# A change to a kernel

A Trainium2 kernel in Tile. Each change is traced through the code before it is run; then its result is given, and at the end why.

## The inputs

From the reference program:

~~~python
D_MODEL = 1024
BATCH = 1
SEQ = 256
DEPTH = 2
DEC_BATCH = 8
DEC_SEQ = 8
PAST_LEN = 2048
PAGE_SIZE = 128
N_MIXERS = 2
N_LAYERS_A = (DEPTH + 1) // 2
N_LAYERS_B = DEPTH // 2
EPS = 1e-6
D_A = 2 * D_MODEL
G_A = 8
DG_A = D_A // G_A
CHUNK_A = 128
H_B = 8
DK_B = D_MODEL // 8
DV_B = 2 * D_MODEL // H_B
D_B = H_B * DV_B
QK_B = 2 * H_B * DK_B
PROJ_B = QK_B + 2 * D_B + 2 * H_B
CONV_B = 4
CHUNK_B = 64
F_BIAS_INIT = 3.0
D_FF = 2816
CONV_F = 3
kernel_name = "hybrid_gmlp_mlstm_convffn_step"
_drawn_inputs = setup_inputs
def setup_inputs(seed: int = 0) -> dict:
    key = jax.random.key(seed)
    ks = jax.random.split(key, 32)
    def nrm(k, shape, scale):
        return jax.random.normal(k, shape, jnp.float32) * scale
    return {
        "x_prompt": nrm(ks[0], (BATCH, SEQ, D_MODEL), 1.0),
        "x_sample": nrm(ks[1], (DEC_BATCH, DEC_SEQ, D_MODEL), 1.0),
        "state_mlstm_C": nrm(ks[2], (N_LAYERS_B, DEC_BATCH, H_B, DK_B, DV_B), 0.1),
        "state_mlstm_n": nrm(ks[3], (N_LAYERS_B, DEC_BATCH, H_B, DK_B), 0.5),
        "state_mlstm_m": nrm(ks[4], (N_LAYERS_B, DEC_BATCH, H_B), 1.0),
        "state_mlstm_conv": nrm(ks[5], (N_LAYERS_B, DEC_BATCH, CONV_B - 1, QK_B), 1.0),
        "state_ffn_conv": nrm(ks[6], (DEPTH, DEC_BATCH, CONV_F - 1, D_FF), 1.0),
        "norm_mix_g": 1.0 + nrm(ks[7], (DEPTH, D_MODEL), 0.02),
        "norm_ffn_g": 1.0 + nrm(ks[8], (DEPTH, D_MODEL), 0.02),
        "final_norm_g": 1.0 + nrm(ks[9], (D_MODEL,), 0.02),
        "a_w_in": nrm(ks[10], (N_LAYERS_A, D_MODEL, 2 * D_A), D_MODEL ** -0.5),
        "a_ln_g": 1.0 + nrm(ks[11], (N_LAYERS_A, D_A), 0.02),
        "a_ln_b": nrm(ks[12], (N_LAYERS_A, D_A), 0.02),
        "a_w_s": nrm(ks[13], (N_LAYERS_A, G_A, CHUNK_A, CHUNK_A), CHUNK_A ** -0.5),
        "a_b_s": 1.0 + nrm(ks[14], (N_LAYERS_A, G_A, CHUNK_A), 0.1),
        "a_w_out": nrm(ks[15], (N_LAYERS_A, D_A, D_MODEL), D_A ** -0.5),
        "b_w_in": nrm(ks[16], (N_LAYERS_B, D_MODEL, PROJ_B), D_MODEL ** -0.5),
        "b_conv_w": nrm(ks[17], (N_LAYERS_B, CONV_B, QK_B), CONV_B ** -0.5),
        "b_conv_b": nrm(ks[18], (N_LAYERS_B, QK_B), 0.02),
        "b_bias_i": nrm(ks[19], (N_LAYERS_B, H_B), 0.1),
        "b_bias_f": F_BIAS_INIT + nrm(ks[20], (N_LAYERS_B, H_B), 0.5),
        "b_gn_g": 1.0 + nrm(ks[21], (N_LAYERS_B, D_B), 0.02),
        "b_w_out": nrm(ks[22], (N_LAYERS_B, D_B, D_MODEL), D_B ** -0.5),
        "f_w_up": nrm(ks[23], (DEPTH, D_MODEL, 2 * D_FF), D_MODEL ** -0.5),
        "f_conv_w": nrm(ks[24], (DEPTH, CONV_F, D_FF), CONV_F ** -0.5),
        "f_conv_b": nrm(ks[25], (DEPTH, D_FF), 0.02),
        "f_w_down": nrm(ks[26], (DEPTH, D_FF, D_MODEL), D_FF ** -0.5),
    }
def setup_inputs(seed=0):
    import zlib
    import numpy as np
    out = dict(_drawn_inputs(seed))
    spreads = {}
    factors = {'final_norm_g': 2.845, 'a_ln_g': 2.909, 'a_ln_b': 2.906, 'b_gn_g': 6.943, 'f_conv_b': 3.72}
    for name, (base, spread) in spreads.items():
        noise = np.random.default_rng([zlib.crc32(name.encode()), seed]).standard_normal(out[name].shape)
        drawn = base * np.exp(spread * noise) if base else spread * noise
        out[name] = __import__('jax').numpy.asarray(drawn.astype(out[name].dtype))
    for name, factor in factors.items():
        out[name] = (out[name] * factor).astype(out[name].dtype)
    return out
~~~

## The kernel

This version passes the check below. Parts that the changes do not touch are left out, as marked.

~~~python
from contextlib import ExitStack, contextmanager
import numpy as np
import concourse.bass as bass
import concourse.bacc as bacc
import concourse.tile as tile
from concourse import mybir
from concourse.bass_utils import run_bass_kernel_spmd
F32 = mybir.dt.float32
F32R = mybir.dt.float32r
I32 = mybir.dt.int32
AF = mybir.ActivationFunctionType
ALU = mybir.AluOpType
MULT, ADD, SUB, MAX = ALU.mult, ALU.add, ALU.subtract, ALU.max
P = 128
EPS = 1e-6
TINY = 1e-37
TP = 256
NB, NS = 8, 8
T = TP + NB * NS
D = 1024
KD = D // P
DA = 2048
KA = DA // P
NH = 8
DK = 128
DV = 256
DFF = 2816
KF = DFF // P
CW = DV + 2
V_MIX, V_FFN, V_FIN, V_GN, V_LG, V_LB, V_CB, V_FB, V_FW, V_CW = 0, 16, 32, 40, 56, 72, 88, 104, 148, 280
NVEC = V_CW + 64
class Net:
    def __init__(self, nc, tc, I, O):
        self.nc, self.tc, self.I, self.O = nc, tc, I, O
    def pin(self, ins):
        self.tc.keep_in_program_order(ins)
    def mm(self, out, lhsT, rhs, start, stop):
        self.pin(self.nc.tensor.matmul(out, lhsT, rhs, start=start, stop=stop))
    def tr(self, out, in_, ident):
        self.pin(self.nc.tensor.transpose(out, in_, ident))
    def tr_some(self, out, in_, ident):
        self.pin(self.nc.tensor.matmul(out, in_, ident, start=True, stop=True, is_transpose=True))
    def mm3(self, out, ah, al, bh, bl, start, stop):
        self.mm(out, ah, bh, start, False)
        self.mm(out, ah, bl, False, False)
        self.mm(out, al, bh, False, stop)
    def weights(self):
        I = self.I
        q = []
        def add(w, b, *groups, k0=0):
            for kn in groups:
                q.append((w, b, k0, kn))
                k0 += kn
# ... lines 54 to 62 left out
        def ffn(l):
            for b in range(2 * KF):
                add(I["f_up"][l], b, 8)
            k0 = 0
            for b in range(KD - 2 * l):
                add(I["f_dn"][l], b, 8, 7, 7)
                if l and b in self.KEEP:
                    add(I["f_dnl"], 0, self.KEEP[b], k0=k0)
                    k0 += self.KEEP[b]
            if l:
# ... lines 73 to 87 stand in the diff
        ffn(1)
        self.wq = q
# ... lines 90 to 98 stand in the diff
        if k0 == 0:
            return cut(self.xx, 0), cut(self.xx, 1024)
        if k0 == 4:
            return cut(self.xx, 2048), cut(self.xl, 0)
        return cut(self.xl, 1024), cut(self.xl, 1536)
    def prefetch(self, n, m):
        nc = self.nc
        while len(self.loaded) < min(n, len(self.wq)):
            w, b, k0, kn = self.wq[len(self.loaded)]
# ... lines 108 to 126 left out
                wh = self.wsp.tile([P, 8, P], F32R, tag="wh", name="wh")
                wl = self.wsp.tile([P, 8, P], F32R, tag="wl", name="wl")
# ... lines 129 to 141 left out
    def behind_split(self):
        with self.tc.issue_after(self.last_split.ins), self.tc.issue_after(self.last_low.ins):
            yield
    def take(self):
        i = self.used
        self.prefetch(i + 1 + self.AHEAD, i + 1 + self.SPLIT_AHEAD)
        self.used += 1
        wl = self.halved[i]
        self.halved[i] = None
        return wl, self.wq[i][3]
    def chunk(self, ps, rhs, first, last):
        (wh, wl), kn = self.take()
        self.rows(ps, wh, wl, kn, rhs, first, last)
    def rows(self, ps, wh, wl, kn, rhs, first, last):
        for k in range(kn):
            xh, xl = rhs(k)
# ... lines 158 to 160 left out
    def block(self, kt, rhs, ps=None):
        if ps is None:
            ps = self.psm.tile([P, 512], F32, tag="pm", name="pm")
        done = 0
        while done < kt:
            kn = self.wq[self.used][3]
            self.chunk(ps, lambda k: rhs(done + k), done == 0, done + kn == kt)
            done += kn
        return ps
# ... lines 170 to 188 left out
    def spread(x):
        return x.rearrange("p (g d s) -> p g d s", g=4, d=2)
    @staticmethod
    def twice(x):
        return x.rearrange("p (g s) -> p g s", g=4).unsqueeze(2).to_broadcast([P, 4, 2, 16])
    def tokens(self, a, t):
        return a[:, (0, P, T - P)[t]:(P, TP, T)[t]]
    def norm_cols(self, parts=None):
        nc = self.nc
        parts = parts or [self.acc]
        pc = self.psa.tile([P, 512], F32, tag="pa", name="pc")
        pv = pc[:, 0:6].rearrange("p (t e) -> p t e", e=2)
# ... lines 201 to 203 left out
        rc = self.tp.tile([P, 3], F32, tag="rc", name="rc", bufs=2)
        ms = self.tp.tile([P, 3], F32, tag="ms", name="ms", bufs=2)
        nc.vector.tensor_scalar(ms, pv[:, :, 0], 1.0 / D, EPS, op0=MULT, op1=ADD)
        nc.gpsimd.tensor_tensor(rc, ms, self.mhalf.to_broadcast([P, 3]), op=ALU.pow)
        self.rc = rc
    def norm_twice(self):
# ... lines 210 to 212 left out
        pc = self.psa.tile([P, 512], F32, tag="pa", name="pc2")
        self.mm(pc[:, 0:2], acc2, self.ones[:, :2], True, True)
        ms = self.tp.tile([P, 1], F32, tag="ms2", name="ms2", bufs=1)
        rc = self.tp.tile([P, 1], F32, tag="rc2", name="rc2", bufs=1)
        nc.vector.tensor_scalar(ms, pc[:, 0:1], 1.0 / D, EPS, op0=MULT, op1=ADD)
        nc.gpsimd.tensor_tensor(rc, ms, self.mhalf, op=ALU.pow)
        self.rc2 = rc
    def norm_row(self):
        nc = self.nc
        rc = self.tp.tile([P, 2, 3], F32R, tag="rc2h", name="rc_hl", bufs=1)
        self.split(rc[:, 0, :], rc[:, 1, :], self.rc)
        dg = self.tp.tile([P, 2, T], F32R, tag="dg", name="dg", bufs=1)
        rc = rc.bitcast(F32)
# ... lines 226 to 230 left out
        pb = self.psa.tile([P, 512], F32, tag="pa", name="pb")
# ... lines 232 to 242 left out
    def norm_root(self, ah, al):
        nc = self.nc
        pb = self.psa.tile([P, 512], F32, tag="pa", name="pb")
# ... lines 246 to 252 left out
        for _ in range(3):
# ... lines 254 to 258 left out
        nc, I = self.nc, self.I
# ... lines 260 to 263 left out
    def enter(self, m):
        self.norm_block(m, V_MIX)
        self.nc.gpsimd.tensor_copy(self.xx[:, m, T:], self.xl[:, m, TP:])
    def x_rhs(self, k):
        return self.xh[:, k, :], self.xl[:, k, :]
    def residual(self, m, ps):
        x = self.xT[:, m, :]
        self.nc.vector.tensor_tensor(x, ps[:, :T], x, op=ADD)
    def residual_norm(self, m, ps, gcol):
# ... lines 273 to 278 stand in the diff
    @contextmanager
    def behind(self, *done):
        with ExitStack() as held:
            for i in done:
                held.enter_context(self.tc.issue_after(i.ins))
            yield
    def layer_a(self):
        nc, tc, I, O = self.nc, self.tc, self.I, self.O
        with tc.tile_pool(name="ya", bufs=1) as yp, tc.tile_pool(name="la", bufs=1) as lp:
# ... lines 288 to 308 left out
                wh = self.wsp.tile([P, 8, P], F32R, tag="wh", name="wh")
                wl = self.wsp.tile([P, 8, P], F32R, tag="wl", name="wl")
# ... lines 311 to 313 left out
                    pr = self.psa.tile([P, 512], F32, tag="pa", name="pr")
# ... lines 315 to 319 left out
            def first_rows(k, pv, wh, wl):
                xs = self.xx[:, k, TP:TP + P]
                xh, xl = [[self.tokens(x[:, k, :], t) for t in range(2)] for x in (self.xh, self.xl)]
# ... lines 323 to 332 left out
            def columns(q, k, pv, wh, wl):
                if q == 0 and k < 2:
                    return first_rows(k, pv, wh, wl)
                xs = self.xx[:, k, TP:TP + P]
                for t in range(2):
                    xh, xl = self.tokens(self.xh[:, k, :], t), self.tokens(self.xl[:, k, :], t)
# ... lines 339 to 346 left out
            def v_gelu(q, pv):
                cs = slice(q * 512, (q + 1) * 512)
                r = slice(64, P)
                vs = lp.tile([P, 512], F32, tag="vs", name="vs", bufs=2)[r]
# ... lines 351 to 358 left out
            for q in range(4):
                pv = [self.psa.tile([P, 512], F32, tag="pa", name="pv") for _ in range(2)] + \
                    [self.psm.tile([P, 512], F32, tag="pm", name="pvs")]
# ... lines 362 to 384 left out
                waiting = pv
# ... lines 386 to 409 left out
            def mix(b):
                g = b // 2
                pm = self.psa.tile([P, 512], F32, tag="pa", name="pmix")
# ... lines 413 to 450 left out
    def ffn(self, l, gnext):
        nc, tc, I, O = self.nc, self.tc, self.I, self.O
        NPAD = 2 + TP + 10 * NB
        NC = NPAD - 2
        with tc.tile_pool(name=f"yf{l}", bufs=1) as yp, tc.tile_pool(name=f"lf{l}", bufs=1) as lp:
# ... lines 456 to 494 left out
            def blk(i, j):
                return self.block(KD, self.x_rhs, self.psa.tile([P, 512], F32, tag="pa", name="pm")
                                  if 3 <= 4 * i + j < 7 else None)
# ... lines 498 to 503 left out
                    p1 = self.psm.tile([P, 512], F32, tag="pm", name="pm")
# ... lines 505 to 519 left out
    def final(self, block, yh, yl, lp):
        nc, I, O = self.nc, self.I, self.O
        pts, rows = {}, []
# ... lines 523 to 532 left out
                pts[q] = [self.psa.tile([P, 512], F32, tag="pa", name="pyt") for _ in range(2)] + \
                    [self.psm.tile([P, 512], F32, tag="pm", name="pyt2")] if q else \
                    [self.psa.tile([P, 512], F32, tag="pa", name="pyt") for _ in range(3)]
# ... lines 536 to 548 left out
        rc = self.tp.tile([P, 3], F32, tag="rc", name="rcf", bufs=2)
# ... lines 550 to 554 left out
        def early(t):
            r, _ = span(t)
            y = lp.tile([P, D], F32, tag="yo", name="yo", bufs=3)[r]
            sq = lp.tile([P, 512], F32, tag="sq_f", name="sq_f", bufs=1)
            for q, n in ((0, 512), (1, 256)):
                z = pts[q][t][r, :n]
                nc.scalar.activation(sq[r, :n], z, AF.Square, scale=1.0 / 32, accum_out=ss[r, t, q:q + 1])
                nc.vector.tensor_tensor(y[:, 512 * q:512 * q + n], z, gB[r, 512 * q:512 * q + n], op=MULT)
            u, w = ms[r, t, 0:1], ms[r, t, 1:2]
            nc.vector.scalar_tensor_tensor(u, ss[r, t, 0:1], EPS, ss[r, t, 1:2], op0=ADD, op1=ADD)
            if t > 0:
                nc.gpsimd.tensor_tensor(w, u, self.mhalf[r], op=ALU.pow)
                nc.vector.scalar_tensor_tensor(vs[:, 0:1] if t == 2 else banks[t][:, TP - 1:TP], u, 32.0, w, op0=MULT, op1=MULT)
            ys[t] = y
        def own(k, t):
            a = banks[t][:, TP:]
            wh, wl = rows[k]
            first, last = k == 0, k == KF - 1
# ... lines 573 to 577 left out
            if t < 2:
                xh, xl = self.tokens(yh[:, k, :T], t), self.tokens(yl[:, k, :], t)
# ... lines 580 to 582 left out
            else:
                xs = yh[:, k, TP:TP + P]
# ... lines 585 to 607 left out
        banks = [self.psm.tile([P, 512], F32, tag="pm", name="py0")] + pts[1][1:]
        vs = lp.tile([P, TP + 1], F32, name="vs_f")[64:]
# ... lines 610 to 619 left out
    def layer_b(self):
        nc, tc, I, O = self.nc, self.tc, self.I, self.O
        mm, mm3 = self.mm, self.mm3
# ... lines 623 to 625 left out
        with ExitStack() as ctx:
# ... lines 627 to 632 left out
            colsT = lp.tile([P, 3, 96], F32, name="cols")
            mk = lp.tile([P, NB + 6], F32, name="mk")
            mxb = lp.tile([P, 64], F32, name="mxb")
            gm = lp.tile([P, 4, NH], F32, name="gm")
# ... lines 637 to 647 left out
            spread, twice = self.spread, self.twice
            def gates(rp):
# ... lines 650 to 663 left out
                def row(name, n=T):
                    return rp.tile([8, n], F32, name=name)
# ... lines 666 to 674 left out
                pg = self.psm.tile([P, 512], F32, tag="pm", name="pg")
# ... lines 676 to 682 left out
                p0 = self.psm.tile([P, 512], F32, tag="pm", name="pm")
# ... lines 684 to 710 left out
                nc.vector.tensor_tensor(wi[:, 64:72], m0, ML, op=SUB)
                nc.scalar.activation(Xf[:, T:392], wi, AF.Exp)
                nc.sync.dma_start(I["rows"][:, :392], Xf)
                nc.vector.tensor_scalar(gnh, self.vecs[:, V_GN:V_GN + 16], 0.5, None, op0=MULT)
                nc.vector.tensor_scalar(g[:, :TP], a[:, :TP], M[:, TP - 1:TP], None, op0=SUB)
                nc.vector.tensor_tensor(seg(g[:, TP:]), seg(a[:, TP:]), ML.unsqueeze(2).to_broadcast([8, NB, NS]), op=SUB)
                nc.scalar.activation(RS[32:40, 0:T], g, AF.Exp)
                nc.sync.dma_start(I["rows"][:, 392:], RS[32:40, TP:T])
                rows_in(0)
# ... lines 720 to 741 stand in the diff
                s = S[h]
                blk = j * NH + h
                pd = pads[(2 * h + j) % 3]
                ps_ = pd[:, 259:].rearrange("p (b e) -> p b e", e=11)
                nc.gpsimd.tensor_copy(ps_[:, :, 0:3], stt[:, blk, :].rearrange("p (b e) -> p b e", e=3))
                nc.vector.tensor_tensor(pd[:, 3:259], ps[:, :TP], self.rb[:, :TP], op=MULT)
                nc.vector.tensor_tensor(ps_[:, :, 3:11], seg(ps[:, TP:T]), seg(self.rb[:, TP:]), op=MULT)
                nc.gpsimd.tensor_copy(nst[:, blk, 0:24].rearrange("p (b e) -> p b e", e=3), ps_[:, :, 8:11])
                nc.gpsimd.tensor_copy(nst[:, blk, 24:27], pd[:, 256:259])
# ... lines 751 to 758 left out
                nc.vector.scalar_tensor_tensor(qs[:, :TP], th[:, :TP], 1.0, cv[:, :TP], op0=ADD, op1=MULT)
                tv, c_ = [x[:, 256:].rearrange("p (b e) -> p b e", e=11)[:, :, 3:11] for x in (th, cv)]
                s["conv"] = nc.vector.scalar_tensor_tensor(seg(qs[:, TP:T]), tv, 1.0, c_, op0=ADD, op1=MULT)
                nm = "kh" if j else "qh"
                n = P if j else TP
                hh = lp.tile([P, n], F32R, tag=nm, name=nm, bufs=1)
                ll = lp.tile([P, n], F32R, tag=nm + "l", name=nm + "l", bufs=1)
                if j:
                    s["ks"] = lp.tile([P, P], F32, tag="ks", name="ks", bufs=1)
# ... lines 768 to 788 stand in the diff
                    nc.scalar.copy(dec, pb[:, 384:392])
                Qd = Qz.rearrange("p (g i r) -> p g i r", g=4, i=2)[:, :, :, :NS]
                nc.vector.scalar_tensor_tensor(Qd, q[:, TP:T].rearrange("p (g i t) -> p g i t", g=4, i=2), 0.5,
                                               pb[:, T:384].rearrange("p (g i t) -> p g i t", g=4, i=2), op0=MULT, op1=MULT)
                w = hp.tile([P, 448], F32, tag="w", name="w", bufs=1)
                nc.vector.scalar_tensor_tensor(w[:, 384:], pb[:, TP:T], colsT[:, 2, h:h + 1], mxb, op0=SUB, op1=MAX)
                with self.behind(*([S[0]["decayed"]] if h == 1 else [])):
                    for (o, c0, t) in ((0, 0, 0), (TP, P, 1)):
                        nc.scalar.activation(w[:, o:o + TP - c0], pb[:, c0:TP], AF.Exp, scale=-1.0, bias=colsT[:, t, h:h + 1])
# ... lines 798 to 805 left out
                Ph = hp.tile([P, 384], F32R, tag="Ph", name="Ph", bufs=1)
                Pl = hp.tile([P, 384], F32R, tag="Pl", name="Pl", bufs=1)
# ... lines 808 to 811 left out
            def sums(h):
                s = S[h]
                if h:
                    nc.gpsimd.tensor_copy(decs[:, h, :], s["rows"][:, 384:392])
                nc.gpsimd.tensor_tensor(nk[:, h, :], s["k"][0][:, TP:T], s["rows"][:, 392:], op=MULT)
            def weigh(h):
                Ph, Pl, _ = S[h]["P"]
                Pf, Pr = S[h]["Pf"]
                self.split(Ph, Pl, Pf[:, :384])
                nc.scalar.activation(Pr, Pf[:, 384:], AF.Copy, scale=mk[:, NB + 5:NB + 6])
# ... lines 822 to 852 stand in the diff
                    nc.scalar.activation(kgh[:, t, :], src, AF.Copy, scale=g)
                    nc.vector.scalar_tensor_tensor(kgl[:, t, :], src, g, kgh[:, t, :].bitcast(F32), op0=MULT, op1=SUB)
                s["kg"] = (kgh, kgl, kz)
            def rows_in(h):
                S[h]["rows"] = lp.tile([P, 456], F32, tag="mb", name="mb", bufs=2)
                nc.sync.dma_start(S[h]["rows"], I["rows"][h:h + 1, :].to_broadcast([P, 456]))
            def state_in(h):
                S[h]["C"] = []
                for i in range(4):
                    C0 = lp.tile([P, 2, CW], F32, tag="C0", name="C0", bufs=8)
                    nc.sync.dma_start(C0, I["C0"][h, :, 2 * i:2 * i + 2, :])
                    S[h]["C"].append(C0)
            def inter(h):
                s = S[h]
                s["num2"] = self.psa.tile([P, 512], F32, tag="pa", name="num")
                for i in range(2):
                    for g in range(4):
                        mm(s["num2"][32 * g:32 * g + 32, :CW], Qz[:, 80 * g + 32 * i:80 * g + 32 * i + 32], s["C"][g][:, i, :],
                           i == 0, False)
            def state_sample(h):
                s = S[h]
                kz = s["kg"][2]
                s["pcs"] = [self.psa.tile([P, 512], F32, tag="pa", name="pcs") for _ in range(4)]
                for i in range(2):
# ... lines 877 to 883 stand in the diff
                for u in range(2):
                    b = 2 * g + u
                    s["decayed"] = nc.scalar.activation(C0[:, u, :DV], C0[:, u, :DV], AF.Copy, scale=dec[:, b:b + 1])
                nc.vector.tensor_tensor(C0[:, :, :DV], C0[:, :, :DV], pcs.rearrange("p (u v) -> p u v", u=2), op=ADD)
                nc.sync.dma_start(O["Cs"][h, :, 2 * g:2 * g + 2, :], C0[:, :, :DV])
# ... lines 889 to 903 stand in the diff
                num, mv, dn = s.pop("num"), mvs[h % 2], dns[h % 2]
                bst = hp.tile([P, 3, 6], F32, tag="bstat", name="bstat", bufs=1)
                for t in range(3):
                    nc.vector.bn_stats(bst[:, t, :], num[t][:, :DV])
                    nc.vector.bn_aggr(mv[:, t, :], bst[:, t:t + 1, :])
                    nc.scalar.activation(dn[:, t:t + 1], num[t][:, DV:DV + 1], AF.Abs)
                rd = hp.tile([P, 3], F32, tag="rd", name="rd", bufs=1)
                nc.vector.tensor_tensor(rd, dn, colsT[:, :, 64 + h], op=MAX)
                nc.vector.scalar_tensor_tensor(rd, rd, EPS, rd, op0=MULT, op1=MULT)
                nc.vector.scalar_tensor_tensor(rd, rd, TINY, mv[:, :, 1], op0=MAX, op1=ADD)
                sl = hp.tile([P, 3], F32, tag="sl", name="sl", bufs=1)
                nc.gpsimd.tensor_tensor(sl, rd, self.mhalf.to_broadcast([P, 3]), op=ALU.pow)
                s["sl"] = num, mv, sl
                if h:
                    scaled(h)
            def scaled(h):
                s = S[h]
                num, mv, sl = s.pop("sl")
                nb = hp.tile([P, 3], F32, tag="nb", name="nb", bufs=1)
                with self.behind(*([S[h + 1]["conv"]] if h + 1 < NH else [])):
                    s["nb"] = nc.vector.scalar_tensor_tensor(nb, mv[:, :, 0], -1.0, sl, op0=MULT, op1=MULT)
                for t in range(3):
                    nc.scalar.activation(hn[:, t, :], num[t][:, :DV], AF.Identity, scale=sl[:, t:t + 1], bias=nb[:, t:t + 1])
            def state_prompt(h):
                s = S[h]
# ... lines 929 to 935 stand in the diff
                nc.gpsimd.tensor_copy(nP[:, h:h + 1], Cp[:, DV:DV + 1])
            def o_epi(h, j, ps):
                o = lp.tile([P, T], F32, tag="ob", name="o_b", bufs=1)
                nc.vector.tensor_tensor(o, ps[:, :T], self.rb, op=MULT)
                th = lp.tile([P, T], F32, tag="tho", name="th_o", bufs=4)
                nc.scalar.activation(th, o, AF.Tanh, scale=0.5)
                S[h].setdefault("o", []).append(th)
            def finish(h):
                s = S[h]
                yh = hp.tile([P, 2, T], F32R, tag="yhb", name="yhb", bufs=6)
                yl = hp.tile([P, 2, T], F32R, tag="ylb", name="ylb", bufs=6)
                for e in range(2):
                    pt = self.psa.tile([P, 512], F32, tag="pa", name="phn")
                    for t in range(2):
                        self.tr(pt[:, t * P:(t + 1) * P], hn[:, t, e * P:(e + 1) * P], self.ident)
                    self.tr_some(pt[:, TP:384].rearrange("p (d g s) -> p d g s", d=2, g=4), hn[:, 2, e * P:(e + 1) * P],
                                 self.ident.rearrange("p (g d s) -> p d g s", g=4, d=2))
                    y = self.tp.tile([P, T], F32, tag="yf", name="y_b", bufs=2)
                    nc.vector.scalar_tensor_tensor(y, s["o"][e], 1.0, pt[:, :T], op0=ADD, op1=MULT)
                    g = gnh[:, 2 * h + e:2 * h + e + 1]
# ... lines 956 to 976 stand in the diff
                dns.append(hp.tile([P, 3], F32, name=f"dn{i}"))
                mvs.append(hp.tile([P, 3, 2], F32, name=f"mv{i}"))
            def blk():
                return self.block(KD, self.x_rhs)
            part, done = {}, {}
            def begin(m):
                part[m] = self.psm.tile([P, 512], F32, tag="pm", name="pm")
                n = self.wq[self.used][3]
                self.chunk(part[m], lambda k: Y[8 + k], True, False)
                done[m] = 8 + n
            def hand_over(h):
                inter(h)
                state_sample(h)
                for g in (0, 1):
                    state_out(h, g)
            def close(h):
                for g in (2, 3):
# ... lines 994 to 1080 stand in the diff
            begin(2)
            nc.gpsimd.tensor_tensor(nS, n0, decs, op=MULT)
            ns = lp.tile([P, NH, NB], F32, name="ns")
            with self.behind(S[h]["yl"]):
                nc.vector.tensor_reduce(ns, nk.rearrange("p h (b s) -> p h b s", s=NS), axis=mybir.AxisListType.X, op=ADD)
            nc.vector.scalar_tensor_tensor(nS, ns, 0.5 * KSC, nS, op0=MULT, op1=ADD)
# ... lines 1087 to 1102 left out
    def run(self):
        nc, tc, I, O = self.nc, self.tc, self.I, self.O
        with tc.tile_pool(name="const", bufs=1) as cp, tc.tile_pool(name="xp", bufs=1) as xp, \
                tc.tile_pool(name="wraw", bufs=4) as wraw, tc.tile_pool(name="wsp", bufs=3) as wsp, \
                tc.tile_pool(name="tp", bufs=2) as tp, \
                tc.tile_pool(name="psm", bufs=3, space=bass.MemoryType.PSUM) as psm, \
                tc.tile_pool(name="psa", bufs=5, space=bass.MemoryType.PSUM) as psa:
            self.wraw, self.wsp, self.tp, self.psm, self.psa = wraw, wsp, tp, psm, psa
            self.xv = xp.tile([P, 16 + KD * T], F32, name="xT")
            self.xT = self.xv[:, 16:].rearrange("p (k t) -> p k t", t=T)
# ... lines 1113 to 1118 stand in the diff
            self.mhalf = cp.tile([P, 1], F32, name="mhalf")
            self.weights()
            nc.vector.memset(self.mhalf, -0.5)
            warm = cp.tile([P, 1], F32, name="warm")
            nc.scalar.activation(warm, self.mhalf, AF.Gelu_apprx_tanh)
            nc.vector.memset(self.ones, 1.0)
            pw = psa.tile([P, 512], F32, tag="pa", name="pw")
# ... lines 1126 to 1135 left out
def _blocks(w, order=None):
# ... lines 1137 to 1141 left out
def _lay_out(i):
# ... lines 1143 to 1162 left out
    order = []
    for p in range(KF // 2):
        order += [2 * p, 2 * p + 1, KF + 2 * p, KF + 2 * p + 1]
    a["f_up"] = np.stack([_blocks(i["f_w_up"][l], order) for l in range(2)])
    a["f_dn"] = np.stack([_blocks(i["f_w_down"][l]) for l in range(2)])
    a["f_dnl"] = np.ascontiguousarray(
        i["f_w_down"][1][:, D - TP:].reshape(KF, P, 2, P).transpose(1, 0, 2, 3)).reshape(1, P, 2 * KF, P)
    a["gfin"] = i["final_norm_g"].reshape(1, D)
# ... lines 1171 to 1179 stand in the diff
        g[:, :, c + 32:c + 40] = w[:, 48 * P + 8:].reshape(KD, P, 8)
    a["b_wg"] = np.ascontiguousarray(g.transpose(1, 0, 2))[None]
    a["b_wo"] = _blocks(i["b_w_out"][0])
    a["b_if"] = np.zeros((40, 1 + NB), w.dtype)
    a["b_if"][:8] = np.concatenate([i["b_bias_i"].T, i["state_mlstm_m"][0].T], axis=1)
    a["b_if"][32:, 0] = i["b_bias_f"][0]
    a["b_state"] = np.ascontiguousarray(i["state_mlstm_conv"][0].reshape(24, 16, P).transpose(2, 1, 0))
# ... lines 1187 to 1214 left out
def kernel(**inputs):
    arrays = _lay_out({k: np.asarray(v) for k, v in inputs.items()})
    nc = bacc.Bacc("TRN2", target_bir_lowering=False, num_devices=1)
    I = {k: nc.dram_tensor("in_" + k, v.shape, F32, kind="ExternalInput").ap() for k, v in arrays.items()}
    O = {k: nc.dram_tensor("out_" + k, s, F32, kind="ExternalOutput").ap() for k, s in _OUTS.items()}
    I["rows"] = nc.dram_tensor("rows", (8, 456), F32, kind="Internal").ap()
# ... lines 1221 to 1235 left out
~~~

## The check

Each version is built for the chip and then run in the instruction-level simulator with its race detector on. The run must end, and the outputs must be finite and agree with the reference within bounds. A version can fail by a data race, a semaphore race, a deadlock, NaN or inf, wrong values, a read of memory that it has not written, or a refusal by the build. The simulator fills memory that was never written with NaN and refuses most reads of bytes that still belong to an earlier tile. Tile gives a tile its slot at its first write; tiles of one tag take their slots in the order in which the code first writes them, while other ready work may be reordered; a deadlock over slots is found when the kernel is built. The race detector takes semaphore waits and drains, with what follows from them, as order. Queue order serves between TensorE's matmuls and transposes, except in the row-tile case below; on another engine it does not order a compute instruction's write after an earlier compute instruction's read, whatever the distance. It also counts as data races, when nothing orders them, two engines on one PSUM bank and 32-partition quadrant, reads included; two matmuls from different row tiles of one tiling mode into one bank and quadrant; and two Pool instructions in which different Q7 cores both read or both write the same 16 partitions, the cores being counted from each operand's start partition. A wait on an engine's compute instruction covers its earlier compute instructions. Most reads of SBUF or PSUM bytes last written under another tensor's name are refused, padding included.

## Change 1, to the kernel above

~~~diff
--- before.py
+++ after.py
@@ -73,15 +73,20 @@
                 add(I["f_dnl"], 0, 4, 4, 4, k0=k0)
         ffn(0)
         add(I["b_wg"], 0, 8)
+        w = {}
         for h in range(NH):
-            for r in range(6):
-                if (h, r) == (NH - 1, 4):
-                    add(I["b_wo"], 0, 4, k0=8)
-                    add(I["b_wo"], 1, 6, k0=8)
-                add(I["b_win"], 6 * h + r, 8)
-                for b in self.EARLY_OUT.get((h, r), ()):
-                    add(I["b_wo"], b, 8)
-        add(I["b_wo"], 2, 6, k0=8)
+            for r, n in enumerate("qkot"):
+                w[n, h] = (I["b_win"], 4 * h + r, 8)
+        for p in range(NH // 2):
+            for c in range(4):
+                w["v", p, c] = (I["b_wv"], 4 * p + c, 2)
+        for m in range(KD):
+            w["y", m] = (I["b_wo"], m, 8)
+        for m in range(3):
+            w["z", m] = (I["b_wo"], m, (4, 6, 6)[m])
+        for x in self.order():
+            b = w[x]
+            add(*b, k0=8 * (x[0] == "z"))
         q.append((I["b_wo"], ((0, 12, 4), (1, 14, 2), (2, 14, 2)), 0, 8))
         for b in range(3, KD):
             add(I["b_wo"], b, 8, k0=8)
@@ -90,9 +95,21 @@
         self.loaded, self.halved, self.used = [], [], 0
     AHEAD, SPLIT_AHEAD = 4, 1
     KEEP = {2: 4, 3: 4, 4: 2}
-    EARLY_OUT = {(4, 5): (0, 1), (5, 3): (2,), (5, 5): (3, 4), (6, 3): (5,), (6, 5): (6, 7)}
+    @staticmethod
+    def order():
+        def values(p):
+            return [("v", p, c) for c in range(4)]
+        o = [("q", 0), ("k", 0), *values(0), ("o", 0), ("q", 1), ("k", 1), ("t", 0), ("o", 1), ("t", 1)]
+        for p in range(1, NH // 2):
+            a, b = 2 * p, 2 * p + 1
+            o += [("q", a), ("k", a), *values(p), ("o", a), ("q", b), ("k", b), ("t", a)]
+            if b < NH - 1:
+                o += [("o", b), ("t", b)]
+            if p == 2:
+                o += [("y", m) for m in range(4)]
+        return o + [("y", m) for m in range(4, 8)] + [("z", 0), ("o", 7), ("z", 1), ("t", 7), ("z", 2)]
     def wide(self, w):
-        return 4 if w is self.I["a_wv"] or w is self.I["a_wv0"] else 2 if w is self.I["f_dnl"] else 1
+        return 4 if w is self.I["a_wv"] or w is self.I["b_wv"] or w is self.I["a_wv0"] else 2 if w is self.I["f_dnl"] else 1
     def room(self, k0, n):
         def cut(x, c):
             return x.rearrange("p k c -> p (k c)")[:, c:c + n * P].rearrange("p (k c) -> p k c", c=P)
@@ -273,6 +290,11 @@
         self.residual(m, ps)
         self.norm_block(m, gcol)
         self.square_block(m)
+        if gcol == V_MIX + 8:
+            rows = self.xs[:, m, :].rearrange("p (j g d s) -> p j d g s", j=2, g=4, d=2)
+            xh, xl = [x[:, m, TP:].rearrange("p (g s) -> p g s", g=4) for x in (self.xh, self.xl)]
+            self.nc.gpsimd.tensor_copy(rows[:, :, 0], xh.unsqueeze(1).to_broadcast([P, 2, 4, 16]))
+            self.nc.gpsimd.tensor_copy(rows[:, 0, 1], xl)
     def split(self, yh, yl, y):
         return (self.nc.scalar.copy(yh, y),
                 self.nc.vector.tensor_tensor(yl, y, yh.bitcast(F32), op=SUB))
@@ -720,22 +742,23 @@
                 rows_in(1)
                 nc.scalar.activation(RS[64:72, 0:T], m, AF.Exp, scale=-1.0)
                 nc.vector.tensor_copy(spread(RS2), twice(RS[:, TP:T]))
-                v_epi(0, 0, self.block(KD, self.x_rhs))
-                v_epi(0, 1, self.block(KD, self.x_rhs))
+                for c in range(4):
+                    values(0, c)
                 o_epi(0, 0, self.block(KD, self.x_rhs))
-                o_epi(0, 1, self.block(KD, self.x_rhs))
-                ps = self.block(KD, self.x_rhs)
+                v_out(0)
                 pb = self.psa.tile([P, 512], F32, tag="pa", name="pMb")
                 mm(pb[:, :392], first, Xz, True, True)
                 S[0]["spread"] = pb
                 pt = self.psa.tile([P, 512], F32, tag="pa", name="pt")
                 for t in range(3):
                     self.tr(pt[:, t * P:(t + 1) * P], RS[:, t * P:(t + 1) * P] if t < 2 else RS2, self.ident)
+                products(0)
+                turn(0)
                 nc.vector.tensor_copy(colsT, pt[:, :384].rearrange("p (t e) -> p t e", e=P)[:, :, :96])
                 nc.vector.tensor_scalar(colsT[:, :, 32:40], colsT[:, :, 32:40], 0.5 * KSC, None, op0=MULT)
                 for i in range(4):
-                    nc.vector.tensor_scalar(gm[:, i, :], colsT[:, 2, 32:40], mk[:, NB + 1 + i:NB + 2 + i], None, op0=MULT)
-                return ps
+                    chosen = nc.vector.tensor_scalar(gm[:, i, :], colsT[:, 2, 32:40], mk[:, NB + 1 + i:NB + 2 + i], None, op0=MULT)
+                return chosen
             S = [dict() for _ in range(NH)]
             Y = {}
             def qk_epi(h, j, ps):
@@ -768,21 +791,71 @@
                     nc.scalar.copy(spread(s["ks"]), twice(qs[:, TP:T]))
                 s["halves"] = self.split(hh, ll, qs[:, :n])
                 s["qk"[j]] = (qs, hh, ll)
-            def v_epi(h, j, ps):
-                vT = lp.tile([P, 384], F32, tag="vT", name="vTb", bufs=2)
-                nc.scalar.copy(vT[:, :TP], ps[:, :TP])
-                nc.scalar.copy(spread(vT[:, TP:]), twice(ps[:, TP:T]))
-                S[h].setdefault("vT", []).append(vT)
-            def scores(h):
+            def values(p, c):
+                s = S[2 * p]
+                if c == 0:
+                    s["pv"] = [self.psa.tile([P, 512], F32, tag="pa", name="pv") for _ in range(2)] + \
+                        [self.psm.tile([P, 512], F32, tag="pm", name="pvs")]
+                pv = s["pv"]
+                (wh, wl), kn = self.take()
+                wh, wl = [x.rearrange("p (k e) c -> p k (e c)", e=4) for x in (wh, wl)]
+                def prompt(t, i):
+                    k = kn * c + i
+                    xh, xl = self.tokens(self.xh[:, k, :], t), self.tokens(self.xl[:, k, :], t)
+                    mm(pv[t], xh, wh[:, i, :], k == 0, False)
+                    mm(pv[t], xl, wh[:, i, :], False, False)
+                    mm(pv[t], xh, wl[:, i, :], False, k == KD - 1)
+                def sample(i):
+                    k = kn * c + i
+                    mm(pv[2], self.xs[:, k, :P], wh[:, i, :], k == 0, False)
+                    mm(pv[2], self.xs[:, k, P:], wl[:, i, :], False, k == KD - 1)
+                if c == KD // kn - 1:
+                    for i in range(kn):
+                        sample(i)
+                    for t in range(2):
+                        for i in range(kn):
+                            prompt(t, i)
+                else:
+                    for i in range(kn):
+                        for t in range(2):
+                            prompt(t, i)
+                        sample(i)
+            def v_out(p):
+                pv = S[2 * p].pop("pv")
+                vs = lp.tile([P, 512], F32, tag="vs", name="vs_b", bufs=2)
+                vx = lp.tile([P, 512], F32, tag="vs", name="vx_b", bufs=2)
+                nc.vector.stream_shuffle(vx, pv[2], [(i + 16) % 32 for i in range(32)])
+                nc.vector.tensor_tensor(vs, vx, pv[2], op=ADD)
+                for t in (2, 0, 1):
+                    src = (vs if t == 2 else pv[t]).rearrange("p (e v) -> p e v", e=2)
+                    sc = self.rc[:, t:t + 1] if t < 2 else self.rc2
+                    hi, lo = vh[:, t, :, :DV], vl[:, t, :, :DV]
+                    s = S[2 * p]
+                    s["vh"] = nc.scalar.activation(hi, src, AF.Copy, scale=sc)
+                    s["vl"] = nc.vector.scalar_tensor_tensor(lo, src, sc, hi.bitcast(F32), op0=MULT, op1=SUB)
+            def of(v, h):
+                return v[:, :, h % 2, :]
+            def products(h):
                 s = S[h]
                 q, qh, ql = s["q"]
                 k, kh, kl = s["k"]
-                rows = s["rows"]
-                pb = s.get("spread", rows)
-                sc = self.psa.tile([P, 512], F32, tag="pa", name="psc")
+                s["sc"] = sc = self.psa.tile([P, 512], F32, tag="pa", name="psc")
                 mm3(sc[:, :TP], kh, kl, qh, ql, True, True)
                 mm(sc[:, TP:384], k[:, P:TP], q[:, P:TP], True, True)
                 mm(sc[:, 384:448], s["ks"], q[:, TP:T], True, True)
+            def turn(h):
+                s = S[h]
+                ks = s["k"][0]
+                s["pk"] = pk = self.psm.tile([P, 512], F32, tag="pm", name="pk")
+                for t in range(3):
+                    self.tr(pk[:, t * P:(t + 1) * P], ks[:, t * P:(t + 1) * P] if t < 2 else s["ks"], self.ident)
+            def scores(h):
+                s = S[h]
+                q, rows = s["q"][0], s["rows"]
+                pb = s.get("spread", rows)
+                if h:
+                    products(h)
+                sc = s["sc"]
                 dec = rows[:, 384:392]
                 if h == 0:
                     dec = decs[:, 0, :]
@@ -822,31 +895,18 @@
                 nc.vector.scalar_tensor_tensor(spread(Ps)[:, :, 0, :], Pf[:, 384:].rearrange("p (g s) -> p g s", g=4),
                                                mk[:, NB:NB + 1], Pr.bitcast(F32).rearrange("p (g s) -> p g s", g=4),
                                                op0=MULT, op1=ADD)
-            def v_nat(h):
-                s = S[h]
-                pv = [self.psa.tile([P, 512], F32, tag="pa", name="pv") for _ in range(2)]
-                dsts = [pv[t // 2][:, (t % 2) * DV:] for t in range(3)]
-                for t in range(3):
-                    for e in range(2):
-                        self.tr(dsts[t][:, e * P:(e + 1) * P], s["vT"][e][:, t * P:(t + 1) * P], self.ident)
-                for t in (2, 0, 1):
-                    dst = dsts[t]
-                    sc = self.rc[:, t:t + 1] if t < 2 else self.rc2
-                    s["vh"] = nc.scalar.activation(vh[:, t, :DV], dst[:, :DV], AF.Copy, scale=sc)
-                    s["vl"] = nc.vector.scalar_tensor_tensor(vl[:, t, :DV], dst[:, :DV], sc, vh[:, t, :DV].bitcast(F32), op0=MULT, op1=SUB)
-            def k_nat(h, bank=None):
-                s = S[h]
-                ks = s["k"][0]
-                pk = bank or self.psa.tile([P, 512], F32, tag="pa", name="pk")
-                for t in range(3):
-                    self.tr(pk[:, t * P:(t + 1) * P], ks[:, t * P:(t + 1) * P] if t < 2 else s["ks"], self.ident)
+            def k_nat(h):
+                s = S[h]
+                if h:
+                    turn(h)
+                pk = s["pk"]
                 kgh = hp.tile([P, 2, P], F32R, tag="kgh", name="kgh", bufs=1)
                 kgl = hp.tile([P, 2, P], F32R, tag="kgl", name="kgl", bufs=1)
                 kz = hp.tile([P, 2, P], F32R, tag="kz", name="kz", bufs=1)
                 src = pk[:, 2 * P:3 * P]
                 for i in range(2):
                     nc.scalar.activation(kz[:, i, :], src, AF.Copy, scale=gm[:, i, h:h + 1])
-                    nc.vector.scalar_tensor_tensor(kz[:, i, :], src, gm[:, 2 + i, h:h + 1], kz[:, i, :].bitcast(F32), op0=MULT, op1=ADD)
+                    s["kz"] = nc.vector.scalar_tensor_tensor(kz[:, i, :], src, gm[:, 2 + i, h:h + 1], kz[:, i, :].bitcast(F32), op0=MULT, op1=ADD)
                 for t in range(2):
                     g = colsT[:, t, 32 + h:33 + h]
                     src = pk[:, t * P:(t + 1) * P]
@@ -877,7 +937,7 @@
                     for v in (vh, vl):
                         for g in range(4):
                             r = slice(32 * g, 32 * g + 32)
-                            mm(s["pcs"][g][:, i * DV:(i + 1) * DV], kz[r, i, :], v[r, 2, :DV], v is vh, v is vl)
+                            mm(s["pcs"][g][:, i * DV:(i + 1) * DV], kz[r, i, :], of(v, h)[r, 2, :DV], v is vh, v is vl)
             def state_out(h, g):
                 s = S[h]
                 dec, C0, pcs = s["P"][2], s["C"][g], s["pcs"][g]
@@ -889,15 +949,16 @@
             def numer(h):
                 s = S[h]
                 Ph, Pl, dec = s["P"]
+                xh, xl = of(vh, h), of(vl, h)
                 num = [self.psa.tile([P, 512], F32, tag="pa", name="num") for _ in range(2)] + [s["num2"]]
                 d = num[2][:, :CW]
-                mm(d, Ps, vh[:, 2, :], False, False)
-                mm(d, Ps, vl[:, 2, :], False, True)
+                mm(d, Ps, xh[:, 2, :], False, False)
+                mm(d, Ps, xl[:, 2, :], False, True)
                 d = num[0][:, :CW]
-                mm3(d, Ph[:, 0:P], Pl[:, 0:P], vh[:, 0, :], vl[:, 0, :], True, True)
+                mm3(d, Ph[:, 0:P], Pl[:, 0:P], xh[:, 0, :], xl[:, 0, :], True, True)
                 d = num[1][:, :CW]
-                mm3(d, Ph[:, P:TP], Pl[:, P:TP], vh[:, 0, :], vl[:, 0, :], True, False)
-                mm3(d, Ph[:, TP:384], Pl[:, TP:384], vh[:, 1, :], vl[:, 1, :], False, True)
+                mm3(d, Ph[:, P:TP], Pl[:, P:TP], xh[:, 0, :], xl[:, 0, :], True, False)
+                mm3(d, Ph[:, TP:384], Pl[:, TP:384], xh[:, 1, :], xl[:, 1, :], False, True)
                 s["num"] = num
             def stats(h):
                 s = S[h]
@@ -929,7 +990,7 @@
                 kgh, kgl, kz = s["kg"]
                 pc = self.psa.tile([P, 512], F32, tag="pa", name="pCp")
                 for t in range(2):
-                    mm3(pc[:, :CW], kgh[:, t, :], kgl[:, t, :], vh[:, t, :], vl[:, t, :], t == 0, t == 1)
+                    mm3(pc[:, :CW], kgh[:, t, :], kgl[:, t, :], of(vh, h)[:, t, :], of(vl, h)[:, t, :], t == 0, t == 1)
                 Cp = hp.tile([P, CW], F32, tag="Cp", name="Cp", bufs=1)
                 nc.scalar.copy(Cp, pc[:, :CW])
                 nc.sync.dma_start(O["Cp"][h], Cp[:, :DV])
@@ -956,21 +1017,20 @@
                     nc.scalar.activation(yh[:, e, :], y, AF.Copy, scale=g)
                     s["yl"] = nc.vector.scalar_tensor_tensor(yl[:, e, :], y, g, yh[:, e, :].bitcast(F32), op0=MULT, op1=SUB)
                     Y[2 * h + e] = (yh[:, e, :], yl[:, e, :])
-            def early(h, r):
-                for m in self.EARLY_OUT.get((h, r), ()):
-                    self.residual(m, self.block(8, lambda k: Y[k]))
+            def out(m):
+                self.residual(m, self.block(8, lambda k: Y[k]))
+            vh = lp.tile([P, 3, 2, CW], F32R, name="vh")
+            vl = lp.tile([P, 3, 2, CW], F32R, name="vl")
+            nc.gpsimd.memset(vh[:, :, :, DV:DV + 1].bitcast(F32), 1.0)
+            nc.gpsimd.memset(vh[:, :, :, DV + 1:].bitcast(F32), 0.0)
+            nc.gpsimd.memset(vl[:, :, :, DV:].bitcast(F32), 0.0)
             with tc.tile_pool(name="rows", bufs=1) as rp:
-                second = gates(rp)
+                chosen = gates(rp)
             hp = ctx.enter_context(tc.tile_pool(name="hb", bufs=1))
-            vh = hp.tile([P, 3, CW], F32R, name="vh")
-            vl = hp.tile([P, 3, CW], F32R, name="vl")
             Qz = hp.tile([P, 4 * 80], F32, name="Qz")
             Ps = hp.tile([P, P], F32R, name="Ps")
             hn = hp.tile([P, 3, DV], F32, name="hn")
             nc.gpsimd.memset(Ps.bitcast(F32), 0.0)
-            nc.gpsimd.memset(vh[:, :, DV:DV + 1].bitcast(F32), 1.0)
-            nc.gpsimd.memset(vh[:, :, DV + 1:].bitcast(F32), 0.0)
-            nc.gpsimd.memset(vl[:, :, DV:].bitcast(F32), 0.0)
             nc.gpsimd.memset(Qz, 0.0)
             dns, mvs = [], []
             for i in range(2):
@@ -994,87 +1054,87 @@
                     state_out(h, g)
                 numer(h)
                 state_prompt(h)
-            scores(0)
-            k_nat(0, self.psm.tile([P, 512], F32, tag="pm", name="pk"))
-            v_nat(0)
-            with self.behind(S[0]["vl"]):
-                weigh(0)
-            for h in range(1, NH):
-                last = h == NH - 1
-                if h == 1:
-                    ps = second
+            def first_of(p):
+                h = 2 * p
+                ps = blk()
+                close(h - 1)
+                qk_epi(h, 0, ps)
+                ps = blk()
+                qk_epi(h, 1, ps)
+                state_in(h)
+                values(p, 0)
+                stats(h - 1)
+                rows_in(h + 1)
+                values(p, 1)
+                values(p, 2)
+                scores(h)
+                weigh(h)
+                k_nat(h)
+                finish(h - 1)
+                values(p, 3)
+                v_out(p)
+                ps = blk()
+                o_epi(h, 0, ps)
+                hand_over(h)
+            def second_of(p):
+                h = 2 * p + 1
+                if p == 0:
+                    with self.behind(chosen):
+                        self.prefetch(0, self.used + 2)
+                ps = blk()
+                if p == 0:
+                    hand_over(h - 1)
                 else:
-                    with self.behind(*([S[1]["decayed"]] if h == 2 else [])):
-                        ps = blk()
                     close(h - 1)
                 qk_epi(h, 0, ps)
-                early(h, 0)
                 ps = blk()
-                if h == 1:
-                    hand_over(0)
-                    with self.behind(S[0]["masked"]):
-                        sums(0)
+                if p == 0:
+                    close(h - 1)
                 qk_epi(h, 1, ps)
-                early(h, 1)
                 state_in(h)
                 ps = blk()
-                if h == 1:
-                    close(0)
+                o_epi(h - 1, 1, ps)
+                stats(h - 1)
+                if h < NH - 1:
+                    rows_in(h + 1)
+                if h < NH - 1:
+                    ps = blk()
+                    o_epi(h, 0, ps)
                 else:
-                    with self.behind_split():
-                        stats(h - 1)
-                if not last:
-                    rows_in(h + 1)
-                v_epi(h, 0, ps)
-                early(h, 2)
-                if h == 1:
-                    stats(0)
-                with self.behind(S[h]["halves"][1]):
-                    self.prefetch(0, self.used + 2)
-                with self.behind(*S[h]["halves"]):
+                    for m in (4, 5):
+                        out(m)
+                scores(h)
+                weigh(h)
+                k_nat(h)
+                if h == NH - 1:
+                    for m in (6, 7):
+                        out(m)
+                finish(h - 1)
+                if h < NH - 1:
                     ps = blk()
-                if h == 1:
-                    with self.behind_split():
-                        scaled(0)
-                v_epi(h, 1, ps)
-                scores(h)
-                if last:
-                    finish(h - 1)
-                weigh(h)
-                k_nat(h, self.psm.tile([P, 512], F32, tag="pm", name="pk"))
-                if 1 < h and not last:
-                    finish(h - 1)
-                if h > 1:
-                    v_nat(h)
-                early(h, 3)
-                if last:
-                    begin(0)
-                else:
-                    with self.behind(*([S[0]["nb"]] if h == 1 else [])):
-                        ps = blk()
-                    o_epi(h, 0, ps)
-                if h > 1:
-                    early(h, 4)
-                if h == 1:
-                    v_nat(h)
-                    finish(0)
-                if not last:
-                    with self.behind(S[h]["vh"], S[h]["vl"]):
-                        ps = blk()
-                    if h == 1:
-                        hand_over(h)
                     o_epi(h, 1, ps)
-                    if h > 1:
-                        hand_over(h)
-                early(h, 5)
+                    if p == 2:
+                        for m in range(4):
+                            out(m)
+                    hand_over(h)
+            scores(0)
+            k_nat(0)
+            with self.behind(S[0]["kz"]):
+                weigh(0)
+            sums(0)
+            for p in range(NH // 2):
+                if p:
+                    first_of(p)
+                second_of(p)
             nc.sync.dma_start(O["b_state"], nst)
             h = NH - 1
-            begin(1)
+            begin(0)
             inter(h)
             numer(h)
             ps = blk()
             stats(h)
             o_epi(h, 0, ps)
+            begin(1)
             state_prompt(h)
             o_epi(h, 1, blk())
             finish(h)
@@ -1113,6 +1173,8 @@
             self.xx = xp.tile([P, KD, TP + P], F32R, name="xh")
             self.xh = self.xx[:, :, :T]
             self.xl = xp.tile([P, KD, T], F32R, name="xl")
+            self.xs = xp.tile([P, KD, 2 * P], F32R, name="xs")
+            nc.gpsimd.memset(self.xs.bitcast(F32), 0.0)
             self.vecs = cp.tile([P, NVEC], F32, name="vecs")
             self.ident = cp.tile([P, P], F32, name="ident")
             self.ones = cp.tile([P, P], F32, name="ones")
@@ -1171,9 +1233,11 @@
     a["f_state"] = np.ascontiguousarray(i["state_ffn_conv"].reshape(2, 16, KF, P).transpose(0, 3, 2, 1))
     order = []
     for h in range(NH):
-        order += [h, NH + h, 16 + 2 * h, 17 + 2 * h, 32 + 2 * h, 33 + 2 * h]
+        order += [h, NH + h, 32 + 2 * h, 33 + 2 * h]
     w = i["b_w_in"][0]
     a["b_win"] = _blocks(w[:, :48 * P], order)
+    a["b_wv"] = np.ascontiguousarray(
+        w[:, 16 * P:32 * P].reshape(4, 2, P, 4, 4, P).transpose(3, 0, 2, 1, 4, 5)).reshape(16, P, 8, P)
     g = np.zeros((KD, P, P), w.dtype)
     for c in (0, 64):
         g[:, :, c:c + 8] = w[:, 48 * P:48 * P + 8].reshape(KD, P, 8)
~~~

### Trace

1. Hunks in order, no judgement yet.
 - `weights`: the queue is rebuilt from `order()`, with `b_wv` entries of kn=2; `wide` is 4 for `b_wv`; `EARLY_OUT` is dropped.
 - `residual_norm`: for `gcol == V_MIX + 8` it fills `self.xs` on gpsimd.
 - `gates`: `values(0, c)`, `v_out(0)`, `products(0)` and `turn(0)` are moved in; it returns `chosen`.
 - `v_epi` and `v_nat` become `values` (2 `pa`, 1 `pm`) and `v_out` (tag `vs`, `vh`, `vl`). `scores` and `k_nat` are split into `products` and `turn`.
 - `state_sample`, `numer` and `state_prompt` index `of(v, h)`. `vh`/`vl` become [P,3,2,CW] in `lp`.
 - The main loop becomes `first_of`/`second_of`; the calls around `stats`, `scaled`, `finish` and `prefetch` are rearranged.
 - `run`: new tile `xs`, 8·256·4 = 8192 bytes per partition. `_lay_out`: new order for `b_win`, and `b_wv`.

2. Does the weight queue agree with consumption?
 - p=0: `order()` gives q0, k0, v0..3, o0, q1, k1, t0, o1, t1. The printed part of `gates` takes `values(0, c)` four times, then `o_epi(0, 0, ...)`. `second_of(0)` takes four blocks for q1, k1, t0, o1, then `ps = blk()` for t1.
 - p=2: `first_of` takes q4, k4, v×4, o4; `second_of` takes q5, k5, t4, o5, t5, then `out(0..3)` against y0..3.
 - p=3: q6, k6, v, o6, q7, k7, t6, then `out(4..7)` against y4..7. The tail `begin(0)`, `blk`, `begin(1)`, `blk`, `begin(2)` matches z0, o7, z1, t7, z2. The orders agree.

3. Does `b_win` index correctly? The new order per head is q, k, o, o, and `4 * h + r` with `"qkot"` gives r = 0..3. `b_wv` reshapes to (c, k, row, pair, e, col) and transposes to (pair, c, row, k, e, col), so entry `4 * p + c` holds two k-blocks by four column blocks. `rearrange("p (k e) c -> p k (e c)", e=4)` yields [P,2,512], and `k = kn * c + i` runs 0..7. This holds.

4. Is the sample product right? In `xs`, d=0 of both j halves holds `xh`, and d=1 of j=0 holds `xl`; the rest stays at the memset zero. `pv[2]` then holds xh·wh + xh·wl in rows d=0 and xl·wh in rows d=1. `stream_shuffle` by 16 within 32 plus an add gives the full sum in both. Each of the two Vector instructions has one PSUM input, and the output is a 2048-byte SBUF tile. The values are sound, provided that the earlier FFN passes `V_MIX + 8`; that call is in left-out lines.

5. Do PSUM slots run out? In `gates`, `pv`×2 is freed by `v_out(0)`, then `pMb`, `pt` and `psc` occupy three of five `pa`, and `pk` holds one of three `pm`. `scores(0)` and `k_nat(0)` precede `hand_over(0)`, whose `num2` plus four `pcs` need all five `pa`. In `first_of`, after `close(h - 1)`, the three `num` banks remain held and `pv` takes two once `pc` is copied out; `stats(h - 1)` frees the `num` banks before `psc`. `pm` then holds `pvs`, `pk` and one block. No cycle is visible.

6. `yhb` has six slots. `finish(6)` reuses head 0's slot, and its code comes after `out(6)` and `out(7)`, the last readers of `Y[0..7]`. `begin(1)` reads `Y[8..13]`, which includes head 6, finished by then. This closes.

7. Is `vh` overwritten early? `v_out(p)` follows `close(2p - 1)` in `first_of`, so `numer` and `state_prompt` of the previous pair were traced first, and Tile draws the write-after-read edge. The ones and zeros in columns DV.. are memset before `gates`, and `v_out` writes only `:DV`. The columns read by `of(vh, h)` are all covered.

8. Now the rearranged normalisation. Which lines write `hn`? Only `scaled`: `nc.scalar.activation(hn[:, t, :], num[t][:, :DV], AF.Identity, ...)`. Who calls `scaled`? `stats` ends with `if h:` / `scaled(h)`, lines the diff does not touch. The old loop had, for head 0, the separate lines `with self.behind_split():` / `scaled(0)`; these are among the deleted lines. The new loop contains no `scaled` call.

9. First trip by hand: p=0 skips `first_of`, and `second_of(0)` has h=1. It reaches `stats(h - 1)`, that is `stats(0)`. There `s["sl"] = num, mv, sl` is stored, and `if h:` is false for 0. `nb` is not made and `hn` is not written. Next come `rows_in(2)`, the o1 block, `scores(1)`, `weigh(1)`, `k_nat(1)` and `finish(h - 1)`, that is `finish(0)`.

10. Could something else have filled `hn`? It is created by `hn = hp.tile([P, 3, DV], F32, name="hn")`, and the memsets beside it name only `Ps` and `Qz`. `finish(0)` runs `self.tr(pt[:, t * P:(t + 1) * P], hn[:, t, e * P:(e + 1) * P], self.ident)` for t = 0, 1 and `tr_some` on `hn[:, 2, ...]`. The first write in the code is `scaled(1)`, reached from `stats(1)` inside `first_of(1)`, after this read. A left-out tail line cannot help, since it comes later still.

11. Could reordering put `scaled(1)` before the transposes? Dependencies follow traced order, so the later write is held behind the earlier read. The read therefore meets bytes never written under the name `hn`, on every schedule. If the memory was used by the `rows` pool before, it belongs to another tile, which is refused too in most reads.

12. Remaining places, briefly. `S[0]["nb"]` and `S[0]["sl"]` have no other printed reader. `sums(0)` is still called, after `weigh(0)`. `behind(chosen)` names the last `gm` write, which exists before `second_of(0)`. The SBUF total cannot be formed: `xs` adds 8192 bytes and `vh`/`vl` add 6192, and `vs` at 4096 replaces `vT` at 3072.

13. Weighing: the queue, layout, slots and accumulation hold as far as printed. The certain fault is head 0's missing `scaled(0)`, which leaves `finish(0)` to transpose an unwritten `hn`. A space refusal at build would come before it, but is only possible. The forecast is a refused read of memory never written, with a builder complaint about the same read or NaN as the lesser alternatives.

Verdict before the run: it reads memory that it has not written, or goes out of bounds (chance of passing: 3 in 100).

### Result

The version produced NaN or inf.

~~~text
NonfiniteError: dt.float32@xT_76_set+16:[[2576, 128], [1, 320]]_acted has 5120 nonfinite elements, 12.5%
~~~

## Trying a fix

Steps 8 to 10 found it: head 0 has no `scaled(0)`. Its `hn` reaches `xT`, whose offset 16 and 320 columns name block 0, through `finish(0)` and `out(0)`. The 5120 elements equal 40 columns of 128; which columns is not printed. `stats` must scale every head.

~~~diff
--- before.py
+++ after.py
@@ -976,6 +976,5 @@
                 nc.gpsimd.tensor_tensor(sl, rd, self.mhalf.to_broadcast([P, 3]), op=ALU.pow)
                 s["sl"] = num, mv, sl
-                if h:
-                    scaled(h)
+                scaled(h)
             def scaled(h):
                 s = S[h]
~~~

`stats(0)` now writes all three parts of `hn` before `finish(0)` transposes them, and `S[1]["conv"]` already exists when `scaled(0)` names it. No tile is added, and the `num` banks are read before `psc` is first written. The 12.5% share is smaller than a wholly unwritten `hn` suggests, so a second source of NaN or a fault in the later heads remains possible. The missing write is nevertheless certain, so a pass is the likelier outcome. Chance of passing: 77 in 100.

The patched version passed the check.

The passing run confirms that head 0's missing scaling was the whole fault that the check saw: this is a cure, and it gives up no part of the change. `scaled(0)` keeps the hold behind `S[1]["conv"]` that its own body names, as before the change; the further hold behind the last split, which the deleted lines put around it, is not restored. The forecast's "No tile is added" is loose: `scaled(0)` makes one more tile of tag `nb`, but in the one slot that the tag already has. The second source of NaN that the forecast allowed for did not show. The patched version was not run on a chip.

## Why change 1 failed

The rule is stated with the check: a version can fail by NaN or inf, and by a read of memory that it has not written. `hn` has one writer, `scaled`, and `stats` skips it for head 0. The kernel before the change was protected by its own `scaled(0)`, placed before `finish(0)`.

A matmul spreads one bad value in a token's column over all 128 outputs, so the 40 columns are likely whole tokens. Why the other 280 stayed finite is not shown.

By the code a chip would also be harmed: `finish(0)` would use leftover bytes for head 0 (not run).

The trace in hindsight. The missing `scaled(0)` was the right cause; steps 8 to 10 decided it by finding the only writer of `hn` and running `second_of(0)`.

The verdict's first form, a read of memory not written, was not what the run reported. NaN or inf (step 13 ranked NaN lesser) was reported at `xT`, in what the message marks `_acted`. Step 11's "which is refused too" is not borne out by any message.

The recounts hold: `xs` 8·256·4 = 8192, `vh`/`vl` growth 2·3·258·4 = 6192, `vs` 4096 against 3072. Step 13's possible space refusal is settled, since both the failing and the patched version built. The queue, layout and slot doubts of steps 2 to 7 are settled for the simulator by the run of the patched version. Steps 4 and 12 leaned on left-out lines.

To carry over. When a loop is rewritten and hand-placed calls for the first trip are deleted, check each function whose body skips that trip, such as `if h:`, and find who now does the skipped write before its reader.
